# Seven-product scheme for part of the FFN up-projections, with weight sums prepared early on GpSimd

A Trainium2 kernel in Tile, reviewed for correctness before it was run.

## The reference

~~~python
import math
import jax, jax.numpy as jnp
from jax import lax
import numpy as np
D_MODEL = 1024
BATCH = 1
SEQ = 512
DEPTH = 1
D_CONV = 1024
CONV_K = 31
D_RNN = 1280
LRU_HEADS = 16
LRU_BLOCK = D_RNN // LRU_HEADS
LRU_CONV_K = 4
LRU_C = 8.0
D_FF = ((int(math.ceil(8 * D_MODEL / 3)) + 255) // 256) * 256
IN_SPLITS = (2 * D_CONV, D_RNN, D_RNN, D_MODEL, D_MODEL)
D_IN = sum(IN_SPLITS)
EPS = 1e-6
kernel_name = "hybrid_conformer_conv_rglru_gated_block"
def rmsnorm(x, g):
    xf = x.astype(jnp.float32)
    y = xf * lax.rsqrt(jnp.mean(xf * xf, axis=-1, keepdims=True) + EPS)
    return (y * g.astype(jnp.float32)).astype(x.dtype)
def layernorm(x, g, b):
    xf = x.astype(jnp.float32)
    mu = jnp.mean(xf, axis=-1, keepdims=True)
    xc = xf - mu
    var = jnp.mean(xc * xc, axis=-1, keepdims=True)
    y = xc * lax.rsqrt(var + EPS) * g.astype(jnp.float32) + b.astype(jnp.float32)
    return y.astype(x.dtype)
def causal_depthwise_conv(u, w, b):
    k, c = w.shape
    u_pad = jnp.pad(u, ((0, 0), (k - 1, 0), (0, 0)))
    y = lax.conv_general_dilated(
        u_pad, w[:, None, :].astype(u.dtype), window_strides=(1,), padding='VALID',
        dimension_numbers=('NWC', 'WIO', 'NWC'), feature_group_count=c)
    return y + b.astype(u.dtype)
def _linear_recurrence_combine(left, right):
    a1, b1 = left
    a2, b2 = right
    return a1 * a2, a2 * b1 + b2
def rg_lru(xb, wa, ba, wx, bx, lam):
    bsz, s, d = xb.shape
    xf = xb.astype(jnp.float32)
    xh = xf.reshape(bsz, s, LRU_HEADS, LRU_BLOCK)
    r = jax.nn.sigmoid(jnp.einsum('bshi,hij->bshj', xh, wa.astype(jnp.float32)).reshape(bsz, s, d)
                       + ba.astype(jnp.float32))
    i = jax.nn.sigmoid(jnp.einsum('bshi,hij->bshj', xh, wx.astype(jnp.float32)).reshape(bsz, s, d)
                       + bx.astype(jnp.float32))
    log_a = -LRU_C * r * jax.nn.softplus(-lam.astype(jnp.float32))
    a = jnp.exp(log_a)
    mult = jnp.sqrt(-jnp.expm1(2.0 * log_a))
    bterm = mult * (i * xf)
    _, h = lax.associative_scan(_linear_recurrence_combine, (a, bterm), axis=1)
    return h.astype(xb.dtype)
def setup_inputs(seed: int = 0) -> dict:
    key = jax.random.key(seed)
    ks = jax.random.split(key, 32)
    f32 = jnp.float32
    L = DEPTH
    def nrm(k, shape, fan_in, scale=1.0):
        return jax.random.normal(k, shape, f32) * (scale * fan_in ** -0.5)
    def small(k, shape, s=0.02):
        return jax.random.normal(k, shape, f32) * s
    x = jax.random.normal(ks[0], (BATCH, SEQ, D_MODEL), f32)
    a0 = jax.random.uniform(ks[16], (L, D_RNN), f32, 0.9, 0.999)
    lru_lambda = jnp.log(a0) - jnp.log1p(-a0)
    return {
        "x": x,
        "norm1_g": 1.0 + small(ks[1], (L, D_MODEL)),
        "w_in": nrm(ks[2], (L, D_MODEL, D_IN), D_MODEL),
        "b_in": small(ks[3], (L, D_IN)),
        "conv_dw_w": nrm(ks[4], (L, CONV_K, D_CONV), CONV_K),
        "conv_dw_b": small(ks[5], (L, D_CONV)),
        "conv_ln_g": 1.0 + small(ks[6], (L, D_CONV)),
        "conv_ln_b": small(ks[7], (L, D_CONV)),
        "conv_w_out": nrm(ks[8], (L, D_CONV, D_MODEL), D_CONV),
        "conv_b_out": small(ks[9], (L, D_MODEL)),
        "lru_conv_w": nrm(ks[10], (L, LRU_CONV_K, D_RNN), LRU_CONV_K),
        "lru_conv_b": small(ks[11], (L, D_RNN)),
        "lru_wa": nrm(ks[12], (L, LRU_HEADS, LRU_BLOCK, LRU_BLOCK), LRU_BLOCK),
        "lru_ba": small(ks[13], (L, D_RNN)),
        "lru_wx": nrm(ks[14], (L, LRU_HEADS, LRU_BLOCK, LRU_BLOCK), LRU_BLOCK),
        "lru_bx": small(ks[15], (L, D_RNN)),
        "lru_lambda": lru_lambda,
        "lru_w_out": nrm(ks[17], (L, D_RNN, D_MODEL), D_RNN),
        "w_mix_out": nrm(ks[18], (L, D_MODEL, D_MODEL), D_MODEL),
        "norm2_g": 1.0 + small(ks[19], (L, D_MODEL)),
        "ffn_w1": nrm(ks[20], (L, D_MODEL, D_FF), D_MODEL),
        "ffn_w3": nrm(ks[21], (L, D_MODEL, D_FF), D_MODEL),
        "ffn_w2": nrm(ks[22], (L, D_FF, D_MODEL), D_FF),
        "norm_f_g": 1.0 + small(ks[23], (D_MODEL,)),
    }
def reference(x, norm1_g, w_in, b_in, conv_dw_w, conv_dw_b, conv_ln_g, conv_ln_b,
              conv_w_out, conv_b_out, lru_conv_w, lru_conv_b, lru_wa, lru_ba, lru_wx,
              lru_bx, lru_lambda, lru_w_out, w_mix_out, norm2_g, ffn_w1, ffn_w3, ffn_w2,
              norm_f_g):
    split_idx = list(np.cumsum(IN_SPLITS)[:-1])
    for l in range(DEPTH):
        h = rmsnorm(x, norm1_g[l])
        z = h @ w_in[l] + b_in[l]
        z_glu, z_rx, z_rg, z_ga, z_gb = jnp.split(z, split_idx, axis=-1)
        u = z_glu[..., :D_CONV] * jax.nn.sigmoid(z_glu[..., D_CONV:])
        u = causal_depthwise_conv(u, conv_dw_w[l], conv_dw_b[l])
        u = jax.nn.silu(layernorm(u, conv_ln_g[l], conv_ln_b[l]))
        y_a = u @ conv_w_out[l] + conv_b_out[l]
        xb = causal_depthwise_conv(z_rx, lru_conv_w[l], lru_conv_b[l])
        hb = rg_lru(xb, lru_wa[l], lru_ba[l], lru_wx[l], lru_bx[l], lru_lambda[l])
        y_b = (hb * jax.nn.gelu(z_rg, approximate=True)) @ lru_w_out[l]
        m = jax.nn.sigmoid(z_ga) * y_a + jax.nn.sigmoid(z_gb) * y_b
        x = x + m @ w_mix_out[l]
        h = rmsnorm(x, norm2_g[l])
        x = x + (jax.nn.silu(h @ ffn_w1[l]) * (h @ ffn_w3[l])) @ ffn_w2[l]
    return rmsnorm(x, norm_f_g)
_drawn_inputs = setup_inputs
def setup_inputs(seed=0):
    import zlib
    import numpy as np
    out = dict(_drawn_inputs(seed))
    spreads = {}
    factors = {'norm1_g': 5.179,
     'b_in': 2.971,
     'conv_dw_b': 16.362,
     'conv_ln_g': 40.078,
     'conv_ln_b': 42.212,
     'conv_b_out': 30.379,
     'lru_conv_b': 11.073,
     'lru_ba': 41.321,
     'lru_bx': 35.742,
     'norm2_g': 16.303,
     'norm_f_g': 24.489}
    for name, (base, spread) in spreads.items():
        noise = np.random.default_rng([zlib.crc32(name.encode()), seed]).standard_normal(out[name].shape)
        drawn = base * np.exp(spread * noise) if base else spread * noise
        out[name] = __import__('jax').numpy.asarray(drawn.astype(out[name].dtype))
    for name, factor in factors.items():
        out[name] = (out[name] * factor).astype(out[name].dtype)
    return out
~~~

## The kernel before

This version passed the check below.

~~~python
from contextlib import ExitStack
import concourse.bass as bass
import concourse.tile as tile
from concourse import mybir
from concourse.masks import make_identity
from concourse._compat import with_exitstack
F32 = mybir.dt.float32
F32R = mybir.dt.float32r
AF = mybir.ActivationFunctionType
ALU = mybir.AluOpType
P = 128
T = 512
D = 1024
DC = 1024
DR = 1280
DF = 2816
KC = 31
KL = 4
EPS = 1e-6
LRU_C = 8.0
NH, HB = 16, 80
NT = T // P
ND = D // P
NR = DR // P
NF = DF // P
SLOTS, SHORT = 69, 5
RAW = 4
HL = 5
AHEAD = 4
WARM = 12
FEW, MANY = 32, 112
LAG = 12
ROWS = [
    ("norm1_g", 8), ("b_in", 52), ("conv_dw_b", 8), ("conv_ln_g", 8), ("conv_ln_b", 8),
    ("conv_b_out", 8), ("lru_conv_b", 10), ("lru_ba", 10), ("lru_bx", 10),
    ("lru_lambda", 10), ("norm2_g", 8), ("lru_conv_w", 40),
    ("conv_dw_w", 248),
]
def gate_pieces():
    out = []
    for j in range(5):
        lo, hi = P * j, P * (j + 1)
        heads = range(lo // HB, (hi - 1) // HB + 1)
        main, runs, blocks, at = [], [], [], 0
        for h in heads:
            c0, c1 = max(lo, HB * h), min(hi, HB * (h + 1))
            main.append((c0 - lo, c1 - c0, c0 - lo, c1 - c0, h, c0 - HB * h, c0 - HB * h))
            for r0, r1 in ((HB * h, c0), (c1, HB * (h + 1))):
                if r1 > r0:
                    assert r0 // P == (r1 - 1) // P
                    runs.append((at, r1 - r0, r0 // P, r0 % P))
                    blocks.append((at, r1 - r0, c0 - lo, c1 - c0, h, r0 - HB * h, c0 - HB * h))
                    at += r1 - r0
        assert at == (112 if j % 2 else FEW)
        out.append((main, runs, blocks))
    return out
@with_exitstack
def tile_block(ctx, tc, a, out):
    nc = tc.nc
    pool = lambda name, bufs, **k: ctx.enter_context(tc.tile_pool(name=name, bufs=bufs, **k))
    consts = pool("consts", 1)
    raws = pool("raws", RAW)
    hls = pool("hls", HL)
    psum = pool("psum", 6, space=bass.MemoryType.PSUM)
    psum2 = pool("psum2", 2, space=bass.MemoryType.PSUM)
    def tiles(tag, bufs):
        p_ = pool(tag, bufs)
        return lambda name, dtype=F32: p_.tile([P, T], dtype, tag=tag, name=name)
    longt, shortt = tiles("long", SLOTS), tiles("short", SHORT)
    def pairt(name, dtype=F32R):
        return longt(f"{name}h", dtype), longt(f"{name}l", dtype)
    def bank(name):
        return psum.tile([P, T], F32, tag="mm", name=name)
    def bank2(name):
        return psum2.tile([P, T], F32, tag="cv", name=name)
    vec, act, pe, pool_e = nc.vector, nc.scalar, nc.tensor, nc.gpsimd
    def sub(eng, o, x, y):
        eng.tensor_tensor(out=o, in0=x, in1=y, op=ALU.subtract)
    def split_to(h, l, full, eng, copy=act.copy):
        copy(h, full)
        sub(eng, l, full, h.bitcast(F32))
        return h, l
    def split(name, full, eng, p_=None, copy=act.copy):
        p_ = p_ or pairt(name)
        return split_to(*p_, full, eng, copy)
    chunks = []
    held = {}
    emitted = [0]
    def wchunk(key, src, kt, cols, where="hl", lo=pool_e, after=None):
        chunks.append((key, src, kt, cols, where, lo, after))
    def emit_chunk():
        key, src, kt, cols, where, lo, after = chunks[emitted[0]]
        emitted[0] += 1
        n = kt * cols
        raw = raws.tile([P, 1024], F32, tag="raw", name=f"raw_{key}")
        rv = raw[:, :n]
        if callable(src):
            src(raw)
        else:
            nc.sync.dma_start(rv.rearrange("p (k n) -> p k n", k=kt), src)
        if where == "hl":
            hl = hls.tile([P, 2, 1024], F32R, tag="hl", name=f"hl_{key}")
            h, l = split_to(hl[:, 0, :n], hl[:, 1, :n], rv, lo)
            if after:
                after(rv, h)
            held[key] = (h.rearrange("p (k n) -> p k n", k=kt), l.rearrange("p (k n) -> p k n", k=kt))
        else:
            held[key] = [
                split_to(longt(f"{key}h{i}", F32R), longt(f"{key}l{i}", F32R), rv[:, i * T : (i + 1) * T], lo)
                for i in range(2)
            ]
    def emit_to(n):
        while emitted[0] < min(len(chunks), n):
            emit_chunk()
    def weights(key, ahead=AHEAD):
        i = next(i for i, c in enumerate(chunks) if c[0] == key)
        emit_to(i + 1 + ahead)
        return held.pop(key)
    w_in = a["w_in"][0].rearrange("(k p) n -> p k n", p=P)
    def w_in_chunk(m):
        wchunk(f"in{m}", w_in[:, :, m * P : (m + 1) * P], ND, P)
    GLU, RX, RG, GA, GB = 0, 16, 26, 36, 44
    pieces = gate_pieces()
    gate_view = lambda v: v.rearrange("p (g e n) -> p g e n", g=2, e=2)
    def gate_chunk(j):
        main, runs, blocks = pieces[j % 5]
        def load(raw):
            pool_e.memset(raw[:, :512], 0.0)
            v = gate_view(raw[:, :512])
            for gi, name in enumerate(("lru_wa", "lru_wx")):
                for ei, blk in ((0, main), (1, blocks)):
                    for r, nr, c, ncol, h, hr, hc in blk:
                        nc.sync.dma_start(v[r : r + nr, gi, ei, c : c + ncol], a[name][0, h + 8 * (j // 5), hr : hr + nr, hc : hc + ncol])
        def below(rv, h):
            if j % 5 % 2 == 0:
                x, y_ = (gate_view(v)[:, :, 1, :] for v in (rv, h))
                vec.tensor_copy(y_[FEW : 2 * FEW], x[:FEW])
                sub(pool_e, y_[2 * FEW : 3 * FEW], x[:FEW], y_[:FEW].bitcast(F32))
        wchunk(f"gate{j}", load, 1, 512, after=below)
    ORDER = """u0 u1 rx0 rx1 gb0 rx2 u2 g0 rx3 gb1 g1 u3 rx4 g2 gb2 r0 r1 u4 g3 rx5 rg0 g4 rx6 rg1 u5 r2 r3 g5 rx7
        gb3 rg2 rx8 g6 rg3 u6 r4 r5 g7 rx9 gb4 rg4 u7 g8 r6 r7 rg5 gb5 g9 rg6 gb6 r8 r9 rg7 gb7 ga0 rg8 ga1 rg9
        ga2 ga3 ga4 ga5 ga6 ga7""".split()
    ORDER = [(t.rstrip("0123456789"), int(t.lstrip("abcdefghijklmnopqrstuvwxyz"))) for t in ORDER]
    for kind, j in ORDER:
        if kind == "g":
            gate_chunk(j)
        elif kind == "u":
            w_in_chunk(GLU + j)
            w_in_chunk(GLU + 8 + j)
        elif kind != "r":
            w_in_chunk({"rx": RX, "rg": RG, "gb": GB, "ga": GA}[kind] + j)
    lru_out = a["lru_w_out"][0].rearrange("(k p) n -> p k n", p=P)
    for j in range(8):
        for hf in range(2):
            wchunk(f"lo{j}_{hf}", lru_out[:, 5 * hf : 5 * hf + 5, j * P : (j + 1) * P], 5, P, lo=vec)
    conv_out = a["conv_w_out"][0].rearrange("(k p) n -> p k n", p=P)
    for j in [0, 4, 1, 5, 2, 6, 3, 7]:
        wchunk(f"co{j}", conv_out[:, :, j * P : (j + 1) * P], ND, P, lo=vec)
    dram = ctx.enter_context(tc.tile_pool(name="dram", bufs=1, space=bass.MemoryType.DRAM))
    class Quartered:
        def __init__(self, name, w, kh, lo, parts=()):
            self.name, self.w, self.kh = name, w, kh
            self.parts = {n: [None] * kh for n in parts}
            self.sums = {(n, k): dram.tile([P, T], F32, tag=f"{name}{n}_{k}", name=f"{name}{n}_{k}") for n in ("t1", "t2", "t3", "t4") if n not in parts for k in range(kh)}
            self.at = {}
            def quarter(n, k):
                if n[0] == "t":
                    return self.sums[n, k][:, :]
                i, h = int(n[1]) - 1, int(n[2]) - 1
                return w[:, k + kh * i, h * T : (h + 1) * T]
            def chunk(key, of):
                def load(raw_t):
                    for i, q in enumerate(of):
                        nc.sync.dma_start(raw_t[:, i * T : (i + 1) * T], quarter(*q))
                for i, q in enumerate(of):
                    self.at[q] = (f"{name}{key}", i)
                wchunk(f"{name}{key}", load, len(of), T, lo=lo)
            for p_ in (("b11", "t1", "b21"), ("t2", "t3", "b22"), ("t4",)):
                p_ = [n for n in p_ if n not in parts]
                for k in range(kh):
                    if len(p_) % 2 and k % 2 == 0:
                        chunk(f"{p_[-1]}_{k}", [(p_[-1], i) for i in (k, k + 1) if i < kh])
                    if len(p_) > 1:
                        chunk(f"{p_[0]}_{k}", [(n, k) for n in p_[:2]])
        def order(self):
            return [j for k in range(self.kh) for j in (k, k + self.kh)]
        def get(self, k, *names, ahead=AHEAD):
            out = []
            for n in names:
                if n in self.parts:
                    out.append(self.parts[n][k])
                    continue
                key, i = self.at[n, k]
                if key not in self.loaded:
                    self.loaded[key] = weights(key, ahead)
                h, l = self.loaded[key]
                out.append((h[:, i, :], l[:, i, :]))
            return out
        loaded = {}
        def make_sums(self, k):
            q = [raws.tile([P, 1024], F32, tag="raw", name=f"{self.name}ws{k}_{i}") for i in range(2)]
            for i, v in enumerate(q):
                nc.sync.dma_start(v, self.w[:, k + self.kh * i, :])
            (q11, q12), (q21, q22) = ((v[:, :T], v[:, T:]) for v in q)
            sub(vec, q22, q22, q12)
            sub(vec, q12, q12, q11)
            vec.tensor_tensor(out=q11, in0=q22, in1=q11, op=ALU.add)
            sub(vec, q21, q21, q11)
            for n, v in (("t1", q12), ("t2", q11), ("t3", q22), ("t4", q21)):
                if n in self.parts:
                    self.parts[n][k] = split(f"{self.name}{n}{k}", v, vec)
                else:
                    nc.sync.dma_start(self.sums[n, k][:, :], v)
    mixq = Quartered("mx", a["w_mix_out"][0].rearrange("(k p) n -> p k n", p=P), ND // 2, vec, ("t1", "t4"))
    w1 = a["ffn_w1"][0].rearrange("(k p) n -> p k n", p=P)
    w3 = a["ffn_w3"][0].rearrange("(k p) n -> p k n", p=P)
    ff_order = [j for k in range(NF // 2) for j in (k, k + NF // 2)]
    for j in ff_order:
        wchunk(f"f1_{j}", w1[:, :, j * P : (j + 1) * P], ND, P, lo=vec)
        wchunk(f"f3_{j}", w3[:, :, j * P : (j + 1) * P], ND, P, lo=vec)
    outq = Quartered("o", a["ffn_w2"][0].rearrange("(k p) n -> p k n", p=P), NF // 2, vec)
    x2_kept = [[dram.tile([P, T], F32, tag=f"x2k{t}{h}", name=f"x2k{t}{h}") for h in range(2)] for t in range(NT)]
    n_rows = sum(n for _, n in ROWS)
    n_first = ROWS[0][1] + ROWS[1][1]
    par = consts.tile([P, n_rows], F32, name="par")
    row_at = lambda c: (0, c) if c < n_first else (1 + (c - n_first) // P, (c - n_first) % P)
    at, col, parts = 0, {}, []
    for name, n in ROWS:
        col[name] = at
        src = a[name]
        src = src.rearrange("l k (c p) -> (l k c) p", p=P) if len(src.shape) == 3 else src.rearrange("l (c p) -> (l c) p", p=P)
        done = 0
        while done < n:
            m = min(n - done, P - row_at(at + done)[1])
            parts.append((at + done, m, src[done : done + m, :]))
            done += m
        at += n
    rowt = [longt(f"rows{b}") for b in range(row_at(n_rows - 1)[0] + 1)]
    def load_rows(i):
        lo, m, src = parts[i]
        b, r = row_at(lo)
        nc.sync.dma_start(rowt[b][r : r + m, :P], src)
    x_nat = a["x"].rearrange("b (t p) d -> p (b t) d", p=P)
    xt = [[longt(f"x{t}{h}") for h in range(2)] for t in range(NT)]
    def load_x(t):
        for h in range(2):
            nc.sync.dma_start(xt[t][h], x_nat[:, t, h * T : (h + 1) * T])
    eps_t = consts.tile([P, 1], F32, name="eps_t")
    vec.memset(eps_t, EPS)
    warm = consts.tile([P, 1], F32, name="warm")
    act.activation(warm, eps_t, AF.Sqrt)
    ident = consts.tile([P, P], F32, name="ident")
    make_identity(nc, ident)
    ones = consts.tile([P, P], F32, name="ones")
    vec.memset(ones, 1.0)
    onesr = consts.tile([P, P], F32R, name="onesr")
    act.copy(onesr, ones)
    wp = bank2("warm")
    for _ in range(WARM):
        pe.matmul(wp[:, :P], ones, ones, start=True, stop=True)
    first = [i for i, (lo, _, _) in enumerate(parts) if lo < n_first]
    load_x(0)
    load_x(1)
    for i in first:
        load_rows(i)
    def rows_turned(c0, c1):
        pt = bank2(f"par_ps{c0}")
        for c in range(c0, c1, P):
            m = min(P, c1 - c)
            pe.transpose(pt[:, c - c0 : c - c0 + m], rowt[row_at(c)[0]][:m, :P], ident[:m, :m])
        vec.tensor_copy(par[:, c0:c1], pt[:, : c1 - c0])
    def pc(name, i):
        return par[:, col[name] + i : col[name] + i + 1]
    def mm3(ps, ws, xs, lo_last=False):
        n = 3 * len(ws)
        i = 0
        three = [((wh, xh), (wh, xl), (wl, xh)) for (wh, wl), (xh, xl) in zip(ws, xs)]
        if lo_last:
            three = [q[:2] for q in three] + [q[2:] for q in three]
        for l, r in (q for qs in three for q in qs):
            pe.matmul(ps, l, r, start=i == 0, stop=i == n - 1)
            i += 1
    def w_tiles(key, kt, ahead=AHEAD):
        h, l = weights(key, ahead)
        return [(h[:, k, :], l[:, k, :]) for k in range(kt)]
    stats = consts.tile([P, 3 * NT, 3], F32, name="stats")
    n_stats = [0]
    def rstd_begin(half, junk):
        i = n_stats[0]
        n_stats[0] += 1
        ss, r = stats[:, i, :2], stats[:, i, 2:3]
        act.activation(junk, half, AF.Square, accum_out=ss[:, 0:1])
        vec.tensor_scalar(out=ss[:, 0:1], in0=ss[:, 0:1], scalar1=1.0 / D, scalar2=EPS, op0=ALU.mult, op1=ALU.add)
        return ss, r
    def rstd_end(begun, half, junk):
        ss, r = begun
        act.activation(junk, half, AF.Square, accum_out=ss[:, 1:2])
        act.activation(r, ss[:, 1:2], AF.Sqrt, scale=1.0 / D, bias=ss[:, 0:1])
        vec.reciprocal(r, r)
        return r
    def rstd_of(halves, junk, between=None):
        begun = rstd_begin(halves[0], junk[0])
        if between:
            between()
        return rstd_end(begun, halves[1], junk[1])
    def turn_half(name, rows, gname, dest, hf, bk, some=range(ND)):
        cs = slice(hf * 256, hf * 256 + 256)
        for c in some:
            ps = bk[c % len(bk)](f"{name}{hf}{c}")
            for t in range(2):
                src = rows[2 * hf + t][c // 4][:, (c % 4) * P : (c % 4 + 1) * P]
                pe.transpose(ps[:, t * P : (t + 1) * P], src, ident)
            g = pc(gname, c)
            h, l = (v[:, cs] for v in dest[c])
            act.activation(h, ps[:, :256], AF.Copy, scale=g)
            last = vec.scalar_tensor_tensor(out=l, in0=ps[:, :256], scalar=g, in1=h.bitcast(F32), op0=ALU.mult, op1=ALU.subtract)
        return last.ins
    def parts_of(pair_tiles, cs=slice(0, T)):
        return [(h[:, cs], l[:, cs]) for h, l in pair_tiles]
    h1p = [pairt(f"h1{c}") for c in range(ND)]
    def norm1_rows(t):
        junk = [shortt(f"n1j{t}{h}") for h in range(2)]
        r = rstd_of(xt[t], junk)
        for h in range(2):
            vec.tensor_scalar(out=xt[t][h], in0=xt[t][h], scalar1=r, scalar2=None, op0=ALU.mult)
    HALVES = [slice(0, 256), slice(256, 512)]
    EARLY = 2
    EARLY_IN = [(GLU + j + 8 * o) for j in range(EARLY) for o in range(2)]
    early = []
    def early_mm(i, hf):
        m = EARLY_IN[i]
        if hf == 0:
            early.append((m, w_tiles(f"in{m}", ND, 0), bank(f"z{m}")))
        _, ws, ps = early[i]
        mm3(ps[:, HALVES[hf]], ws, parts_of(h1p, HALVES[hf]), lo_last=hf == 0)
    ET = mybir.EngineType
    with tc.manual_schedule(engines={ET.PE, ET.Activation, ET.DVE, ET.SP}):
        norm1_rows(0)
        norm1_rows(1)
        rows_turned(0, n_first)
        emit_to(1)
        turn_half("tx", xt, "norm1_g", h1p, 0, [bank, bank, bank, bank2])
        emit_to(2)
        load_x(2)
        load_x(3)
        norm1_rows(2)
        norm1_rows(3)
        emit_to(3)
        for i in range(len(parts)):
            if i not in first:
                load_rows(i)
        early_mm(0, 0)
        early_mm(1, 0)
        turn_half("tx", xt, "norm1_g", h1p, 1, [bank2, bank, bank])
        emit_to(4)
        early_mm(2, 0)
        early_mm(3, 0)
        rows_turned(n_first, n_rows)
        for i in range(4):
            early_mm(i, 1)
    h1 = parts_of(h1p)
    lam = par[:, col["lru_lambda"] : col["lru_lambda"] + NR]
    sm = consts.tile([P, 6, NR], F32, name="sm")
    ab, e, s, s2, po, c4 = (sm[:, i, :] for i in range(6))
    vec.tensor_scalar(out=e, in0=lam, scalar1=-1.0, scalar2=None, op0=ALU.mult)
    vec.tensor_tensor(out=ab, in0=lam, in1=e, op=ALU.max)
    vec.tensor_scalar(out=c4, in0=e, scalar1=0.0, scalar2=None, op0=ALU.max)
    act.activation(e, ab, AF.Exp, scale=-1.0)
    vec.tensor_scalar(out=s, in0=e, scalar1=2.0, scalar2=None, op0=ALU.add)
    vec.reciprocal(s, s)
    vec.tensor_tensor(out=s, in0=s, in1=e, op=ALU.mult)
    vec.tensor_tensor(out=s2, in0=s, in1=s, op=ALU.mult)
    n_terms = 9
    vec.tensor_scalar(out=po, in0=s2, scalar1=1.0 / (2 * n_terms - 1), scalar2=1.0 / (2 * n_terms - 3), op0=ALU.mult, op1=ALU.add)
    for k in range(n_terms - 3, -1, -1):
        vec.tensor_tensor(out=po, in0=po, in1=s2, op=ALU.mult)
        vec.tensor_scalar(out=po, in0=po, scalar1=1.0 / (2 * k + 1), scalar2=None, op0=ALU.add)
    vec.tensor_tensor(out=po, in0=po, in1=s, op=ALU.mult)
    vec.scalar_tensor_tensor(out=c4, in0=po, scalar=2.0, in1=c4, op0=ALU.mult, op1=ALU.add)
    c8 = consts.tile([P, NR], F32, name="c8")
    vec.tensor_scalar(out=c8, in0=c4, scalar1=-LRU_C / 2, scalar2=None, op0=ALU.mult)
    vec.tensor_scalar(out=c4, in0=c4, scalar1=-LRU_C / 4, scalar2=None, op0=ALU.mult)
    bh = consts.tile([P, 2, NR], F32, name="bh")
    for g, name in enumerate(("lru_ba", "lru_bx")):
        vec.tensor_scalar(out=bh[:, g, :], in0=par[:, col[name] : col[name] + NR], scalar1=0.5, scalar2=None, op0=ALU.mult)
    def b_in(m):
        return pc("b_in", m)
    ready = {m: ps for m, _, ps in early}
    def in_mm(m):
        if m in ready:
            return ready.pop(m)
        ws = w_tiles(f"in{m}", ND)
        ps = bank(f"z{m}")
        mm3(ps, ws, h1)
        return ps
    u = []
    un = []
    def dw(c, s):
        return pc("conv_dw_w", (KC - 1 - s) * 8 + c)
    def beside():
        tot = None
        for c0 in range(0, 8, 2):
            while len(u) < c0 + 2:
                yield
            cs = (c0, c0 + 1)
            acc = {}
            for c in cs:
                acc[c] = bank2(f"cv{c}")
                act.activation(acc[c], u[c], AF.Identity, scale=dw(c, 0), bias=pc("conv_dw_b", c))
            for s in range(1, KC):
                for c in cs:
                    vec.scalar_tensor_tensor(out=acc[c][:, s:], in0=u[c][:, : T - s], scalar=dw(c, s), in1=acc[c][:, s:], op0=ALU.mult, op1=ALU.add)
                    yield
            for c in cs:
                act.copy(u[c], acc[c])
                yield
        uc = u
        def column_mean(name, tot, scale):
            ps = bank2(f"{name}p")
            for i, v in enumerate(tot):
                pe.matmul(ps, onesr, v, start=i == 0, stop=i == 1)
            act.activation(ps, ps, AF.Copy, scale=scale)
            return ps
        def pause(n):
            for _ in range(n):
                yield
        tot = longt("lnmt")
        vec.tensor_tensor(out=tot, in0=uc[0], in1=uc[1], op=ALU.add)
        for c in range(2, 8):
            yield
            vec.tensor_tensor(out=tot, in0=tot, in1=uc[c], op=ALU.add)
        tot = split("lnms", tot, vec)
        yield from pause(LAG)
        mean = column_mean("lnm", tot, 1.0 / DC)
        yield
        tot = longt("lnvt")
        for c in range(8):
            sub(vec, uc[c], uc[c], mean)
            q = tot if c == 0 else shortt(f"sq{c}")
            act.activation(q, uc[c], AF.Square)
            yield
            if c:
                vec.tensor_tensor(out=tot, in0=tot, in1=q, op=ALU.add)
                yield
        tot = split("lnvs", tot, vec)
        yield from pause(LAG)
        rs = column_mean("lnv", tot, 1.0 / DC)
        act.activation(rs, rs, AF.Sqrt, bias=eps_t)
        vec.reciprocal(rs, rs)
        yield from pause(5)
        for c in range(8):
            vec.tensor_tensor(out=uc[c], in0=uc[c], in1=rs, op=ALU.mult)
            yield
            act.activation(uc[c], uc[c], AF.Silu, scale=pc("conv_ln_g", c), bias=pc("conv_ln_b", c))
            un.append(split(f"un{c}", uc[c], vec))
            yield
    side = beside()
    def run_beside(n):
        for _ in range(n):
            next(side, None)
    def glu(j):
        pv = in_mm(GLU + j)
        run_beside(6 if j > 1 else 0)
        pg = in_mm(GLU + 8 + j)
        sg = shortt(f"sg{j}")
        act.activation(sg, pg, AF.Sigmoid, bias=b_in(GLU + 8 + j))
        uj = longt(f"u{j}")
        vec.scalar_tensor_tensor(out=uj, in0=pv, scalar=b_in(GLU + j), in1=sg, op0=ALU.add, op1=ALU.mult)
        u.append(uj)
        run_beside(6 if j else 0)
    xb, xbp = [], []
    def rx(j):
        ps = in_mm(RX + j)
        act.activation(ps, ps, AF.Identity, bias=b_in(RX + j))
        o = longt(f"xb{j}")
        lw = lambda s: pc("lru_conv_w", (KL - 1 - s) * NR + j)
        act.activation(o, ps, AF.Identity, scale=lw(0), bias=pc("lru_conv_b", j))
        for s in range(1, KL):
            vec.scalar_tensor_tensor(out=o[:, s:], in0=ps[:, : T - s], scalar=lw(s), in1=o[:, s:], op0=ALU.mult, op1=ALU.add)
        xb.append(o)
        p_ = pairt(f"xb{j}")
        split(f"xb{j}", o, vec, p_)
        xbp.append(p_)
        ext_in(j)
    ext = {}
    def ext_in(i):
        g5, i5 = i - i % 5, i % 5
        for j5 in range(5):
            for at_, nr, tl, r0 in pieces[j5][1]:
                if tl != i5:
                    continue
                key = g5 + j5
                if key not in ext:
                    ext[key] = pairt(f"ext{key}") if j5 % 2 else (longt(f"ext{key}", F32R),)
                src = [v[r0 : r0 + nr, :].bitcast(F32) for v in xbp[i]]
                places = [(0, at_, 0), (1, at_, 1)] if j5 % 2 else [(0, at_ + FEW * k, k % 2) for k in range(3)]
                for d, at0, k in places:
                    nc.sync.dma_start(ext[key][d][at0 : at0 + nr, :].bitcast(F32), src[k])
    hs = xb
    def gates(j):
        hv, lv = (gate_view(v[:, 0, :]) for v in weights(f"gate{j}"))
        j5 = j % 5
        banks = []
        for g in range(2):
            ps = bank(f"g{j}_{g}")
            (wh, oh), (wl, ol) = ((v[:, g, 0, :], v[:, g, 1, :]) for v in (hv, lv))
            xh, xl = xbp[j]
            mms = [(wh, xh), (wh, xl), (wl, xh)]
            if j5 % 2:
                eh, el = ext[j]
                mms += [(l[:MANY], r[:MANY]) for l, r in ((oh, eh), (oh, el), (ol, eh))]
            else:
                mms.append((oh[: 3 * FEW], ext[j][0][: 3 * FEW]))
            for k, (l, r) in enumerate(mms):
                pe.matmul(ps, l, r, start=k == 0, stop=k == len(mms) - 1)
            banks.append(ps)
        r_, i_ = banks
        th = longt(f"th{j}")
        act.activation(th, r_, AF.Tanh, scale=0.5, bias=bh[:, 0, j : j + 1])
        act.activation(i_, i_, AF.Tanh, scale=0.5, bias=bh[:, 1, j : j + 1])
        A = longt(f"ea{j}")
        act.activation(A, th, AF.Exp, scale=c8[:, j : j + 1], bias=c8[:, j : j + 1])
        act.activation(r_, th, AF.Tanh, scale=c4[:, j : j + 1], bias=c4[:, j : j + 1])
        vec.scalar_tensor_tensor(out=r_, in0=A, scalar=1.0, in1=r_, op0=ALU.add, op1=ALU.mult)
        vec.scalar_tensor_tensor(out=xb[j], in0=i_, scalar=1.0, in1=xb[j], op0=ALU.add, op1=ALU.mult)
        vec.tensor_scalar(out=A, in0=r_, scalar1=1.0, scalar2=None, op0=ALU.add)
        vec.scalar_tensor_tensor(out=th, in0=A, scalar=1.0, in1=r_, op0=ALU.add, op1=ALU.mult)
        rec[j] = A, th
    rec = {}
    def recur(j):
        A, m2 = rec.pop(j)
        mu = bank(f"mu{j}")
        act.activation(mu, m2, AF.Sqrt, scale=-0.25)
        vec.tensor_tensor(out=mu, in0=xb[j], in1=mu, op=ALU.mult)
        vec.tensor_tensor_scan(xb[j], A, mu, 0.0, op0=ALU.mult, op1=ALU.add)
    sgb, sga = [None] * 8, [None] * 8
    def sig(base, j, dest, name):
        ps = in_mm(base + j)
        dest[j] = longt(f"{name}{j}")
        act.activation(dest[j], ps, AF.Sigmoid, bias=b_in(base + j))
    y = []
    def rg(j):
        ps = in_mm(RG + j)
        act.activation(ps, ps, AF.Gelu_apprx_tanh, bias=b_in(RG + j))
        vec.tensor_tensor(out=ps, in0=hs[j], in1=ps, op=ALU.mult)
        y.append(split(f"y{j}", ps, vec))
    for kind, j in ORDER:
        if kind == "u":
            glu(j)
        elif kind == "rx":
            rx(j)
            run_beside(4)
        elif kind == "g":
            gates(j)
        elif kind == "r":
            recur(j)
        elif kind == "rg":
            rg(j)
            run_beside(6)
        elif kind == "gb":
            sig(GB, j, sgb, "sgb")
            run_beside(6)
        else:
            sig(GA, j, sga, "sga")
            run_beside(8)
    for j in range(8):
        ws = w_tiles(f"lo{j}_0", 5) + w_tiles(f"lo{j}_1", 5)
        ps = bank(f"yb{j}")
        mm3(ps, ws, y)
        vec.tensor_tensor(out=sgb[j], in0=ps, in1=sgb[j], op=ALU.mult)
        run_beside(8)
        if j in (2, 4, 6):
            mixq.make_sums(j // 2 - 1)
    yb = sgb
    run_beside(1000)
    add = lambda o, x, y: vec.tensor_tensor(out=o, in0=x, in1=y, op=ALU.add)
    LO, HI = HALVES
    class Sevenfold:
        def __init__(self, q):
            self.q, self.uv, self.ops = q, [], []
            self.name, self.kh = q.name, q.kh
        def tile(self, j, make):
            k, i = j % self.kh, j // self.kh
            if i == 0:
                self.uv.append((longt(f"{self.name}u{k}"), longt(f"{self.name}v{k}")))
            for dst, cs in zip(self.uv[k], HALVES):
                make(cs, dst[:, HALVES[i]])
            if i:
                self.pair(k, *self.uv[k])
        def pair(self, k, ua, va):
            n = self.name
            u_ = split(f"{n}us{k}", ua, vec)
            s1 = shortt(f"{n}s1{k}")[:, LO]
            add(s1, va[:, LO], va[:, HI])
            sp = longt(f"{n}s1p{k}", F32R)
            split_to(sp[:, LO], sp[:, HI], s1, vec)
            e = longt(f"{n}e{k}")
            sub(vec, e[:, HI], ua[:, LO], va[:, LO])
            sub(vec, va[:, LO], s1, ua[:, LO])
            sub(vec, e[:, LO], ua[:, HI], va[:, LO])
            self.ops.append((u_, sp, e, va))
        def product(self, banks, i, x_, w_, start, stop, again=False):
            (xh, xl), (wh, wl) = x_, w_
            ts = slice(i * P, (i + 1) * P)
            for n, (l_, r_) in enumerate(((xh, wh), (xh, wl), (xl, wh))):
                pe.matmul(banks[i], l_[:, ts], r_, start=start and n == 0, stop=stop and n == 2, skip_group_check=again)
        def run(self, sums, begun, end):
            n, kh, get = self.name, self.kh, self.q.get
            quarter = lambda p_, cs: tuple(v[:, cs] for v in p_)
            plus = lambda t, h, b_: add(sums[t][h], b_, sums[t][h])
            late = []
            r1, r2, r5 = ([bank(f"{n}{r}{i}") for i in range(2)] for r in ("r1", "r2", "r5"))
            for k in range(kh):
                wb21, wb11, wt1 = get(k, "b21", "b11", "t1")
                u_, sp, e, va = self.ops[k]
                todo = [(r1, quarter(u_, LO), wb11), (r2, quarter(u_, HI), wb21), (r5, (sp[:, LO], sp[:, HI]), wt1)]
                ends = k == kh - 1
                order = [(r, i) for i in range(2) for r in (0, 1)] + [(2, 0), (2, 1)] if ends else [(r, i) for r in range(3) for i in range(2)]
                for r, i in order:
                    self.product(todo[r][0], i, *todo[r][1:], k == 0, ends)
                    if ends and r == 1:
                        plus(i, 0, r1[i])
                        plus(i, 0, r2[i])
                late.append((split(f"{n}eb{k}", e, vec), split(f"{n}vb{k}", va, vec)))
                if k == 0:
                    begun()
            r2, r7 = [bank(f"{n}r3{i}") for i in range(2)], [bank2(f"{n}r7{i}") for i in range(2)]
            def second(k, wb22, wt2, wt3):
                e, va = late[k]
                todo = [(r7, quarter(e, HI), wt3), (r1, quarter(va, LO), wt2), (r2, quarter(e, LO), wb22)]
                ends = k == kh - 1
                order = [(r, i) for i in range(2) for r in (1, 2)] + [(0, 0), (0, 1)] if ends else [(r, i) for r in range(3) for i in range(2)]
                for r, i in order:
                    self.product(todo[r][0], i, *todo[r][1:], r != 1 and k == 0, ends, r == 1)
            def third(i, ks):
                for k in ks:
                    self.product(r1, i, quarter(late[k][1], HI), *get(k, "t4"), False, k == kh - 1, True)
            for k in range(kh - 1):
                second(k, *get(k, "b22", "t2", "t3"))
                if k == 0:
                    for i in range(2):
                        plus(i, 1, r5[i])
                        plus(2 + i, 1, r5[i])
            act.activation(warm, late[-1][1][0][:, :1].bitcast(F32), AF.Sqrt, scale=0.0, bias=eps_t)
            last = get(kh - 1, "b22", "t2", "t3", ahead=AHEAD - 1)
            end(lambda: second(kh - 1, *last), plus, r1, r2, r7, third)
    m7 = Sevenfold(mixq)
    for n, j in enumerate(mixq.order()):
        ws = w_tiles(f"co{j}", ND)
        ps = bank(f"ya{j}")
        mm3(ps, ws, un)
        o = sga[j]
        vec.scalar_tensor_tensor(out=o, in0=ps, scalar=pc("conv_b_out", j), in1=o, op0=ALU.add, op1=ALU.mult)
        m7.tile(j, lambda cs, dst: add(dst, o[:, cs], yb[j][:, cs]))
        if n == 0:
            mixq.make_sums(3)
    x2 = [[longt(f"x2{t}{h}") for h in range(2)] for t in range(NT)]
    for t in range(NT):
        for h in range(2):
            nc.sync.dma_start(x2[t][h], x_nat[:, t, h * T : (h + 1) * T])
    h2p = [pairt(f"h2{c}") for c in range(ND)]
    xs = []
    def mix_end(second, plus, r1, r2, r7, third):
        sc = [[longt(f"xs{t}{h}") for h in range(2)] for t in range(NT)]
        xs.extend(sc)
        begun = [rstd_begin(x2[t][0], sc[t][0]) for t in range(2)]
        def scaled(t, h):
            r = rstd_end(begun[t], x2[t][h], sc[t][h])
            for i in range(2):
                vec.tensor_scalar(out=sc[t][i], in0=x2[t][i], scalar1=r, scalar2=None, op0=ALU.mult)
                nc.sync.dma_start(x2_kept[t][i][:, :], x2[t][i])
        with tc.manual_schedule(engines={ET.PE, ET.Activation, ET.DVE}):
            second()
            plus(0, 1, r1[0])
            plus(0, 1, r2[0])
            plus(2, 1, r1[0])
            plus(1, 1, r1[1])
            plus(1, 1, r2[1])
            plus(3, 1, r1[1])
            for t in range(2):
                scaled(t, 1)
            for i in range(2):
                third(i, range(2))
            for q in range(2):
                turn_half("th", xs, "norm2_g", h2p, 0, [bank], range(4 * q, 4 * q + 4))
                for i in range(2):
                    third(i, [2 + q])
            for i in range(2):
                plus(2 + i, 1, r7[i])
                plus(2 + i, 0, r7[i])
            begun.extend(rstd_begin(x2[t][1], sc[t][1]) for t in (2, 3))
            emit_to(emitted[0] + 1)
            for i in range(2):
                plus(2 + i, 0, r1[i])
            for t in (2, 3):
                scaled(t, 0)
    m7.run(x2, lambda: None, mix_end)
    o7 = Sevenfold(outq)
    def ffn_out(j, p1, p3):
        s_ = shortt(f"si{j}")
        act.activation(s_, p1, AF.Silu)
        o7.tile(j, lambda cs, dst: vec.tensor_tensor(out=dst, in0=s_[:, cs], in1=p3[:, cs], op=ALU.mult))
        if j >= NF // 2:
            with tc.issue_after(turned):
                outq.make_sums(j - NF // 2)
    first_two = ff_order[:EARLY]
    wf = [(w_tiles(f"f1_{j}", ND, 0), w_tiles(f"f3_{j}", ND, 0)) for j in first_two]
    pf = [(bank(f"f1_{j}"), bank(f"f3_{j}")) for j in first_two]
    for hf in range(2):
        if hf:
            turned = turn_half("th", xs, "norm2_g", h2p, 1, [bank2])
        for i in range(EARLY):
            for w_, p_ in zip(wf[i], pf[i]):
                mm3(p_[:, HALVES[hf]], w_, parts_of(h2p, HALVES[hf]))
    h2 = parts_of(h2p)
    with tc.issue_after(turned):
        emit_to(emitted[0] + 3)
    for i, j in enumerate(first_two):
        ffn_out(j, *pf[i])
    for j in ff_order[EARLY:]:
        p1, p3 = bank(f"f1_{j}"), bank(f"f3_{j}")
        mm3(p1, w_tiles(f"f1_{j}", ND), h2)
        mm3(p3, w_tiles(f"f3_{j}", ND), h2)
        ffn_out(j, p1, p3)
    x2 = [[longt(f"x2b{t}{h}") for h in range(2)] for t in range(NT)]
    gf = pairt("gf", F32)
    o_nat = out.rearrange("b (t p) d -> p (b t) d", p=P)
    def loads():
        for t in range(NT):
            for h in range(2):
                nc.sync.dma_start(x2[t][h], x2_kept[t][h][:, :])
        for h in range(2):
            nc.sync.dma_start(gf[h], a["norm_f_g"][h * T : (h + 1) * T].partition_broadcast(P))
    def finish(t, rest=None):
        h = 1 if rest else 0
        o = [shortt(f"of{t}{i}") for i in range(2)]
        def scaled(i):
            vec.tensor_tensor(out=o[i], in0=x2[t][i], in1=gf[i], op=ALU.mult)
        def between():
            scaled(h)
            if rest:
                rest()
            scaled(1 - h)
        r = rstd_of([x2[t][h], x2[t][1 - h]], [bank(f"jk{t}{i}") for i in range(2)], between)
        vec.tensor_scalar(out=o[1 - h], in0=o[1 - h], scalar1=r, scalar2=None, op0=ALU.mult)
        if t == 2:
            vec.tensor_scalar(out=o[h], in0=o[h], scalar1=r, scalar2=None, op0=ALU.mult)
        else:
            act.activation(o[h], o[h], AF.Copy, scale=r)
        for i in (1 - h, h):
            nc.sync.dma_start(o_nat[:, t, i * T : (i + 1) * T], o[i])
    def out_end(second, plus, r1, r2, r7, third):
        kh, hold = outq.kh, 3
        second()
        for i in range(2):
            plus(i, 1, r1[i])
            plus(i, 1, r2[i])
            plus(2 + i, 1, r1[i])
        for i in range(2):
            finish(i)
        for i in range(2):
            for h in (1, 0):
                plus(2 + i, h, r7[i])
        for k in range(kh - hold):
            for i in range(2):
                third(i, [k])
        for k in range(kh - hold, kh):
            outq.get(k, "t4")
        for i in range(2):
            def rest():
                third(i, range(kh - hold, kh))
                plus(2 + i, 0, r1[i])
            finish(2 + i, rest)
    o7.run(x2, loads, out_end)
_INS = [
    "x", "norm1_g", "w_in", "b_in", "conv_dw_w", "conv_dw_b", "conv_ln_g", "conv_ln_b",
    "conv_w_out", "conv_b_out", "lru_conv_w", "lru_conv_b", "lru_wa", "lru_ba", "lru_wx",
    "lru_bx", "lru_lambda", "lru_w_out", "w_mix_out", "norm2_g", "ffn_w1", "ffn_w3", "ffn_w2",
    "norm_f_g",
]
_OUTS = [((1, T, D), "float32")]
def kernel(**inputs):
    import numpy as _np
    import concourse.bacc as _bacc
    import concourse.tile as _tile
    from concourse import mybir as _mybir
    from concourse.bass_utils import run_bass_kernel_spmd as _run
    nc = _bacc.Bacc("TRN2", target_bir_lowering=False, num_devices=1)
    arrays, args = {}, {}
    for name in _INS:
        arr = _np.ascontiguousarray(inputs[name])
        arrays[f"in_{name}_dram"] = arr
        args[name] = nc.dram_tensor(f"in_{name}_dram", arr.shape, _mybir.dt.from_np(arr.dtype), kind="ExternalInput").ap()
    outs = [
        nc.dram_tensor(f"out_{i}_dram", shape, _mybir.dt.from_np(_np.dtype(dtype)), kind="ExternalOutput").ap()
        for i, (shape, dtype) in enumerate(_OUTS)
    ]
    with _tile.TileContext(nc) as tc:
        tile_block(tc, args, outs[0])
    r = _run(nc, [arrays], core_ids=[0])
    return r.results[0]["out_0_dram"]
~~~

## The change

For column pairs k = 2 to 6, the two FFN up-projections are computed with seven block products instead of eight, splitting the contraction, the output features and the time axis in halves. The weight sums t1 to t4 are formed on the Pool engine during the input-projection phase, when that engine has spare time, and parked in DRAM tiles. The sums of the normalised input are formed once in `f_inputs`. Each pair's gate and up results share one PSUM bank and go straight into the existing `Sevenfold.pair` of the down-projection, whose own weight sums are rescheduled through `out_sums`.

~~~diff
--- before.py
+++ after.py
@@ -29,8 +29,10 @@
 AHEAD = 4
 WARM = 12
 FEW, MANY = 32, 112
 LAG = 12
+SEVEN = (2, 3, 4, 5, 6)
+SUMS_AT, SUMS_STEP = 4, 3
 ROWS = [
     ("norm1_g", 8), ("b_in", 52), ("conv_dw_b", 8), ("conv_ln_g", 8), ("conv_ln_b", 8),
     ("conv_b_out", 8), ("lru_conv_b", 10), ("lru_ba", 10), ("lru_bx", 10),
     ("lru_lambda", 10), ("norm2_g", 8), ("lru_conv_w", 40),
@@ -213,12 +215,42 @@
                     nc.sync.dma_start(self.sums[n, k][:, :], v)
     mixq = Quartered("mx", a["w_mix_out"][0].rearrange("(k p) n -> p k n", p=P), ND // 2, vec, ("t1", "t4"))
     w1 = a["ffn_w1"][0].rearrange("(k p) n -> p k n", p=P)
     w3 = a["ffn_w3"][0].rearrange("(k p) n -> p k n", p=P)
-    ff_order = [j for k in range(NF // 2) for j in (k, k + NF // 2)]
-    for j in ff_order:
-        wchunk(f"f1_{j}", w1[:, :, j * P : (j + 1) * P], ND, P, lo=vec)
-        wchunk(f"f3_{j}", w3[:, :, j * P : (j + 1) * P], ND, P, lo=vec)
+    KF = NF // 2
+    f_sums = {(n, k): dram.tile([P, 1024], F32, tag=f"f{n}_{k}", name=f"f{n}_{k}") for k in SEVEN for n in ("t1", "t2", "t3", "t4")}
+    def f_quarter(n, k, w_, c0, c1):
+        c, j = 4 * (int(n[1]) - 1), k + KF * (int(n[2]) - 1)
+        return w_[:, c + c0 : c + c1, j * P : (j + 1) * P]
+    def f_chunk(n, k):
+        def load(raw_t):
+            if n[0] == "t":
+                nc.sync.dma_start(raw_t, f_sums[n, k][:, :])
+            else:
+                for i, w_ in enumerate((w1, w3)):
+                    nc.sync.dma_start(raw_t[:, i * T : (i + 1) * T].rearrange("p (k n) -> p k n", k=4), f_quarter(n, k, w_, 0, 4))
+        wchunk(f"f{n}_{k}", load, 8, P, lo=vec)
+    def make_f_sums(k, i, c):
+        names = ("b11", "b12", "b21", "b22")
+        raw = raws.tile([P, 1024], F32, tag="raw", name=f"fws{k}_{i}_{c}")
+        q11, q12, q21, q22 = q = [raw[:, 256 * n : 256 * n + 256] for n in range(4)]
+        for n, v in zip(names, q):
+            nc.sync.dma_start(v.rearrange("p (k n) -> p k n", k=2), f_quarter(n, k, (w1, w3)[i], c, c + 2))
+        sub(pool_e, q22, q22, q12)
+        sub(pool_e, q12, q12, q11)
+        pool_e.tensor_tensor(out=q11, in0=q22, in1=q11, op=ALU.add)
+        sub(pool_e, q21, q21, q11)
+        at = T * i + P * c
+        for n, v in (("t1", q12), ("t2", q11), ("t3", q22), ("t4", q21)):
+            nc.sync.dma_start(f_sums[n, k][:, at : at + 256], v)
+    for k in range(KF):
+        if k in SEVEN:
+            for n in ("b11", "b21", "b22", "t1", "t2", "t3", "t4"):
+                f_chunk(n, k)
+        else:
+            for j in (k, k + KF):
+                wchunk(f"f1_{j}", w1[:, :, j * P : (j + 1) * P], ND, P, lo=vec)
+                wchunk(f"f3_{j}", w3[:, :, j * P : (j + 1) * P], ND, P, lo=vec)
     outq = Quartered("o", a["ffn_w2"][0].rearrange("(k p) n -> p k n", p=P), NF // 2, vec)
     x2_kept = [[dram.tile([P, T], F32, tag=f"x2k{t}{h}", name=f"x2k{t}{h}") for h in range(2)] for t in range(NT)]
     n_rows = sum(n for _, n in ROWS)
     n_first = ROWS[0][1] + ROWS[1][1]
@@ -543,9 +575,12 @@
         ps = in_mm(RG + j)
         act.activation(ps, ps, AF.Gelu_apprx_tanh, bias=b_in(RG + j))
         vec.tensor_tensor(out=ps, in0=hs[j], in1=ps, op=ALU.mult)
         y.append(split(f"y{j}", ps, vec))
-    for kind, j in ORDER:
+    pieces_left = [(k, i, c) for k in SEVEN for i in range(2) for c in (0, 2)]
+    for n, (kind, j) in enumerate(ORDER):
+        if n >= SUMS_AT and (n - SUMS_AT) % SUMS_STEP == 0 and pieces_left:
+            make_f_sums(*pieces_left.pop(0))
         if kind == "u":
             glu(j)
         elif kind == "rx":
             rx(j)
@@ -695,16 +730,20 @@
             for t in (2, 3):
                 scaled(t, 0)
     m7.run(x2, lambda: None, mix_end)
     o7 = Sevenfold(outq)
+    sums_of = iter(range(KF))
+    def out_sums(n):
+        with tc.issue_after(turned):
+            for _ in range(n):
+                k = next(sums_of, None)
+                if k is not None:
+                    outq.make_sums(k)
     def ffn_out(j, p1, p3):
         s_ = shortt(f"si{j}")
         act.activation(s_, p1, AF.Silu)
         o7.tile(j, lambda cs, dst: vec.tensor_tensor(out=dst, in0=s_[:, cs], in1=p3[:, cs], op=ALU.mult))
-        if j >= NF // 2:
-            with tc.issue_after(turned):
-                outq.make_sums(j - NF // 2)
-    first_two = ff_order[:EARLY]
+    first_two = [0, KF]
     wf = [(w_tiles(f"f1_{j}", ND, 0), w_tiles(f"f3_{j}", ND, 0)) for j in first_two]
     pf = [(bank(f"f1_{j}"), bank(f"f3_{j}")) for j in first_two]
     for hf in range(2):
         if hf:
@@ -716,13 +755,78 @@
     with tc.issue_after(turned):
         emit_to(emitted[0] + 3)
     for i, j in enumerate(first_two):
         ffn_out(j, *pf[i])
-    for j in ff_order[EARLY:]:
-        p1, p3 = bank(f"f1_{j}"), bank(f"f3_{j}")
-        mm3(p1, w_tiles(f"f1_{j}", ND), h2)
-        mm3(p3, w_tiles(f"f3_{j}", ND), h2)
-        ffn_out(j, p1, p3)
+    f_in = {n: [] for n in ("a11", "a12", "a22", "s1", "s2", "s3", "s4")}
+    def f_inputs():
+        for k in range(4):
+            a1, a2 = [longt(f"hf{c}") for c in (k, k + 4)]
+            for v, c in ((a1, k), (a2, k + 4)):
+                pool_e.tensor_tensor(out=v, in0=h2p[c][0].bitcast(F32), in1=h2p[c][1].bitcast(F32), op=ALU.add)
+            g = [longt(f"hs{k}_{i}") for i in range(2)]
+            s1, s2, s3, s4 = (v[:, cs] for v in g for cs in HALVES)
+            add(s1, a1[:, HI], a2[:, HI])
+            sub(vec, s2, s1, a1[:, LO])
+            sub(vec, s3, a1[:, LO], a1[:, HI])
+            sub(vec, s4, a2[:, LO], s2)
+            s12, s34 = [split(f"hs{k}_{i}", v, vec) for i, v in enumerate(g)]
+            for n, p_, cs in (
+                ("a11", h2p[k], LO), ("a12", h2p[k + 4], LO), ("a22", h2p[k + 4], HI),
+                ("s1", s12, LO), ("s2", s12, HI), ("s3", s34, LO), ("s4", s34, HI),
+            ):
+                f_in[n].append(tuple(v[:, cs] for v in p_))
+    with tc.issue_after(turned):
+        f_inputs()
+    def ffn_seven(k):
+        u_, v_ = longt(f"ou{k}"), longt(f"ov{k}")
+        def product(ps, x_, w_, again=False):
+            h, l = weights(f"f{w_}_{k}")
+            for i in range(2):
+                for c, (xh, xl) in enumerate(f_in[x_]):
+                    for m, (lw, rx_) in enumerate(((h, xh), (h, xl), (l, xh))):
+                        pe.matmul(
+                            ps[:, HALVES[i]], lw[:, 4 * i + c, :], rx_, start=not (again or i or c or m),
+                            stop=bool(i and c == 3 and m == 2), skip_group_check=True,
+                        )
+        def out_of(c, dst):
+            act.activation(c[:, LO], c[:, LO], AF.Silu)
+            vec.tensor_tensor(out=dst, in0=c[:, LO], in1=c[:, HI], op=ALU.mult)
+        r1, r2, r3, r5, r7 = bank(f"fr1_{k}"), bank2(f"fr2_{k}"), bank(f"fr3_{k}"), bank2(f"fr5_{k}"), bank(f"fr7_{k}")
+        product(r1, "a11", "b11")
+        c11 = shortt(f"c11_{k}")
+        act.copy(c11, r1)
+        product(r2, "a12", "b21")
+        add(c11, r2, c11)
+        out_of(c11, u_[:, LO])
+        product(r3, "s4", "b22")
+        product(r5, "s1", "t1")
+        product(r1, "s2", "t2", True)
+        q = shortt(f"q_{k}")
+        act.copy(q, r1)
+        add(q, r5, q)
+        c12 = shortt(f"c12_{k}")
+        add(c12, r3, q)
+        out_of(c12, u_[:, HI])
+        product(r7, "s3", "t3")
+        c21 = shortt(f"c21_{k}")
+        act.copy(c21, r7)
+        add(q, r7, q)
+        out_of(q, v_[:, HI])
+        product(r1, "a22", "t4", True)
+        add(c21, r1, c21)
+        out_of(c21, v_[:, LO])
+        o7.uv.append((u_, v_))
+        o7.pair(k, u_, v_)
+    for k in range(1, KF):
+        if k in SEVEN:
+            ffn_seven(k)
+            continue
+        for j in (k, k + KF):
+            p1, p3 = bank(f"f1_{j}"), bank(f"f3_{j}")
+            mm3(p1, w_tiles(f"f1_{j}", ND), h2)
+            mm3(p3, w_tiles(f"f3_{j}", ND), h2)
+            ffn_out(j, p1, p3)
+        out_sums(1 if k < SEVEN[-1] else 3)
     x2 = [[longt(f"x2b{t}{h}") for h in range(2)] for t in range(NT)]
     gf = pairt("gf", F32)
     o_nat = out.rearrange("b (t p) d -> p (b t) d", p=P)
     def loads():
~~~

## The check

The check is the build for the chip, then a run in the instruction-level simulator with its race detector on. The run must end, and the outputs must be finite and agree with the reference within bounds. The ways it can end:

A. it passes
B. a data race: two accesses to the same memory (SBUF, PSUM or DRAM) that nothing orders, a PSUM bank conflict among them
C. a semaphore race: a wait that different increments can meet, or an increment or clear that is not ordered with a wait and can change what the wait sees
D. deadlock or hang: instructions wait on each other for ever, whether the build finds the cycle, the simulator stops, or the run times out
E. NaN or inf turns up in an output or on the way
F. wrong values: finite, but they differ from the reference by more than the check allows
G. a read of memory that was never written or still holds another tile's data, or an access out of bounds
H. the build refuses the kernel: no space, an operand or instruction that the hardware rules do not allow, or a check of the builder such as low-precision accumulation
I. the chip stops the program with an error

## The review, before the run

**Algebra.** Take A as h transposed and B as the weights.
- `make_f_sums` gives t3 = B22−B12, t1 = B12−B11, t2 = t3+B11 and t4 = B21−t2. That t4 is Winograd's T4 negated.
- `f_inputs` gives s1 = A21+A22, s2 = s1−A11, s3 = A11−A21 and s4 = A12−s2.
- C11 is r1+r2. After `product(r1, "s2", "t2", True)`, r1 holds U2.
- q = U2+P5 and c12 = q+P3. Then q+P7 is C22.
- c21 = P7+U2+P4', which is right given the negated t4.
- Destinations `u_[:, LO]`, `u_[:, HI]`, `v_[:, LO]` and `v_[:, HI]` match what `Sevenfold.tile` would write.

**Layout.** `f_chunk` puts w1 in columns 0–511 and w3 in 512–1023, four chunks of 128 each. `lw[:, 4 * i + c, :]` reads the same order. The stored pieces use `at = T * i + P * c`, with c in 0 and 2, so 0, 256, 512 and 768 are all covered. No unwritten DRAM column is read.

**Sums written before they are loaded.**
- There are 20 pieces (5×2×2). ORDER has 64 entries, and n = 4, 7, …, 61 gives exactly 20 calls, so none is left over.
- `out_sums` makes 1 after k=1, then up to 3 after each of k=7, 8, 9 and 10. That is enough for all 11.
- At `f3_21` the four look-ahead chunks of `outq` are ob21_0, ob11_0, ob11_1 and ob21_2. They need only t1 of k=0 and k=1, made by k=7.
- The sums are pool tiles in DRAM, so Tile orders store and load. Four partial stores into one DRAM tile are new, but their columns are disjoint and the load covers all of them.

**hl and raw slots.** Chunks are listed b11, b21, b22, t1, t2, t3, t4, and `ffn_seven` consumes them in that order. With `AHEAD = 4`, at most five hl tiles are live against `HL = 5`. The chunks around `first_two` keep their old order. `make_f_sums` holds one raw tile and `make_sums` two, of four.

**Long slots (69).** `f_inputs` leaves 16 tiles live and h2p another 16. At k=6 there are 30 from earlier pairs, plus 32, plus u and v: 64. `pair(6)` comes after the last use of `f_in`, and even without that release the count would be 68. At k=10 it is 50+16+2 = 68, as before the change. `f_in` is gone before `o7.run`.

**Short slots.** c11 is dead before q, and c12 before c21. With the pair's s1, everything fits in five.

**PSUM.** r1, r3 and r7 come from six banks; r2 and r5 come from two. No vector instruction has two PSUM inputs, and Pool touches none.

The least trusted place is `start=not (again or i or c or m)` in `product`. Only the first matmul on LO starts, and HI begins with start false. The Trainium skill's PSUM page says a starting matmul clears the written bits of the whole 2 KiB bank over the quadrants it writes. M = 128 covers all four quadrants, so HI's first write overwrites.

LO's bits are not cleared again, because HI never starts. Same-bank accesses within a tensor stay in order, so no HI write precedes the start. The two later rounds on r1 find all bits set and accumulate. The ACT copies of r1 are ordered before the next PE write as ordinary write-after-read.

`skip_group_check=True` covers the unusual grouping. The earlier version used that flag only with start false, so its pairing with a starting matmul is the one untested combination.

**Pool operands.** `h2p[c][0].bitcast(F32)` follows an existing pattern. Everything is SBUF, the same partitions and fp32. The in-place chains are elementwise on equal ranges.

**Numerics.** One Winograd level with three split products per block costs a small factor over fp32-level error. The mix and down projections already carry the same scheme. Adding h and l back restores h2 to near fp32 before the sums.

**Names and closures.** `f_chunk` binds n and k as parameters. `uv` and `ops` are appended in k order. `ff_order` has no remaining use.

Chances: A 85, B 3, C 1, D 3, E 1, F 3, G 2, H 2, I 0.
Forecast: A

## The result

The version passed the check.

## An earlier try

An earlier version of this change produced NaN or inf:

~~~text
NonfiniteError: ft1_6_102 has 65536 nan elements, 50%
~~~

From that version to this one:

~~~diff
--- before.py
+++ after.py
@@ -31,7 +31,7 @@
 FEW, MANY = 32, 112
 LAG = 12
 SEVEN = (2, 3, 4, 5, 6)
-SUMS_AT, SUMS_STEP = 10, 3
+SUMS_AT, SUMS_STEP = 4, 3
 ROWS = [
     ("norm1_g", 8), ("b_in", 52), ("conv_dw_b", 8), ("conv_ln_g", 8), ("conv_ln_b", 8),
     ("conv_b_out", 8), ("lru_conv_b", 10), ("lru_ba", 10), ("lru_bx", 10),
~~~

## Why

**Every column of the sum tiles is written before it is loaded.** This is the one place where an earlier try decides.
- `pieces_left` holds 5 × 2 × 2 = 20 pieces. ORDER has 64 entries, so n runs from 0 to 63.
- With `SUMS_AT, SUMS_STEP = 4, 3` the calls fall at n = 4, 7, …, 61, which is 20.
- The earlier try had `SUMS_AT` at 10. Its calls fell at n = 10, 13, …, 61, which is 18. The two pieces left over were (6, 1, 0) and (6, 1, 2).
- By `at = T * i + P * c` those are columns 512–767 and 768–1023 of the four k = 6 tiles. That is half of 128 × 1024, or 65536 elements.
- The tool text says the same: `ft1_6_102 has 65536 nan elements, 50%`. t1 is the first sum loaded for a pair, so it shows first.
- Only the start constant differs between the two versions. Starts at 5 or 6 would also give 20 calls, and 7 would give 19 (not run). Nothing in the code checks that the list is empty; `and pieces_left` guards only the opposite case.

**Store before load.** The sums go to tiles of the `dram` pool, and `f_chunk` reads them through `f_sums[n, k][:, :]`. Tile tracks those accesses and makes the load wait for all four partial stores. All pieces are issued in the ORDER loop, and the FFN chunks stand later in the list, after the mix chunks.

**The shared PSUM bank.** `start=not (again or i or c or m)` starts only the first matmul on LO.
- By the Trainium skill's PSUM page, that clears the written bits of the whole bank. The first write to HI therefore overwrites, and both halves keep their bits for the later rounds on r1.
- A start on each half would have cleared LO's bits when HI began. The s2·t2 round would then have overwritten the gate half of P1 and given wrong finite values (not run).
- The copies `act.copy(c11, r1)` and `act.copy(q, r1)` read r1 between rounds, and Tile makes the next matmul wait for them.

**The algebra.** The Pool chain `sub(pool_e, q21, q21, q11)` gives B21 − t2, the negative of the usual fourth sum, and `add(c21, r1, c21)` adds it. q becomes U2 + P5, is read for c12, and only then becomes C22 through `add(q, r7, q)`. Swapping those two uses would put P7 into C12 (not run).

**Slots and order.** Chunks are listed b11, b21, b22, t1 to t4, and `ffn_seven` takes them in that order, with one in use and four ahead against `HL = 5`. `o7.uv` and `o7.ops` grow in k order, so `self.uv[k]` stays valid for the ordinary pairs after k = 6.

**The down-projection sums.** `out_sums` makes one after k = 1, three after each of 7 to 9, and the one that is left after 10. The look-ahead at `f3_21` reaches t1 of k = 0 and 1 only, both made by then.

**Not settled.** The evidence gives neither the error against the bounds nor the time gained. It does not show whether `skip_group_check=True` is needed, or how close any pool came to full.

## On a chip

The pass shows the order and the values in the simulator; no chip run is shown. The kernel relies on a start clearing the whole bank's written bits, which the PSUM page of the Trainium skill reports as measured on trn2. How far Pool's new elementwise work in the input phase and VectorE hold each other up on their shared SBUF port is not shown.

## The review in hindsight

The forecast was right. For the fault that the earlier try really had, the deciding step was "n = 4, 7, …, 61 gives exactly 20 calls, so none is left over". It was joined with "0, 256, 512 and 768 are all covered", so both the number of pieces and the columns they fill were counted. The same two counts with a start of 10 give 18 calls and a half-empty tile, which is what the tool reported.

The PSUM step was sound as well. It worked out that HI never starts, so LO's bits survive for the later rounds on r1.

One count stops short. The review adds the pair's four new long tiles at k = 6 to reach 68. At k = 10 it stops at "50+16+2 = 68". `pair(10)` also takes four, so 72 would be needed against 69 if nothing were freed. What closes it is that the last matmuls reading h2p precede `pair(10)` in the code, so 16 slots can return. "As before the change" covers this only indirectly.

The review could also have said that the count of 20 has little room, with starts of 4 to 6 giving 20 and 7 giving 19, and that nothing asserts it.

## What to carry to other kernels

When a fixed list of work is spread over the trips of another loop by a start and a step, count the trips that fire and compare with the list's length; a guard on an empty list does not report leftovers. Turn any leftover into the exact columns left unwritten: here that matched the reported 50% NaN. When two column groups on the same quadrants of one PSUM bank are accumulated again later, check that no matmul issued there after the first one starts before the last round is done, because on trn2 a start clears the bits of the whole bank over the quadrants it writes.
